# A change to a kernel

A Trainium2 kernel in raw Bass. Each change is traced through the code before it is run; then its result is given, and at the end why.

## The inputs

From the reference program:

~~~python
D_MODEL = 1024
BATCH = 1
SEQ = 1024
DEPTH = 2
GRID_W = 64
CTX_LEN = 256
Q_BLOCK = 128
ROPE_BASE = 10000.0
RMS_EPS = 1e-6
LN_EPS = 1e-5
MLA_HEADS = 8
MLA_Q_LORA = 384
MLA_KV_LORA = 256
MLA_NOPE = 64
MLA_ROPE = 32
MLA_V = 64
MLA_QK = MLA_NOPE + MLA_ROPE
MLA_SCALE = MLA_QK ** -0.5
HEAD_DIM = 64
GQA_HEADS = 8
GQA_KV_HEADS = 2
GQA_GROUP = GQA_HEADS // GQA_KV_HEADS
GQA_SCALE = HEAD_DIM ** -0.5
MIX_WIDTH = MLA_HEADS * MLA_V + GQA_HEADS * HEAD_DIM
IN_SPLITS = (MLA_Q_LORA,
             MLA_Q_LORA + MLA_KV_LORA,
             MLA_Q_LORA + MLA_KV_LORA + MLA_ROPE,
             MLA_Q_LORA + MLA_KV_LORA + MLA_ROPE + GQA_HEADS * HEAD_DIM,
             MLA_Q_LORA + MLA_KV_LORA + MLA_ROPE + (GQA_HEADS + GQA_KV_HEADS) * HEAD_DIM)
IN_COLS = MLA_Q_LORA + MLA_KV_LORA + MLA_ROPE + (GQA_HEADS + 2 * GQA_KV_HEADS) * HEAD_DIM
N_GROUPS = 4
EXPERTS_PER_GROUP = 8
N_EXPERTS = N_GROUPS * EXPERTS_PER_GROUP
TOP_K = 2
D_FF_EXPERT = 512
MOE_BLOCK = 128
def setup_inputs(seed: int = 0) -> dict:
    key = jax.random.key(seed)
    ks = jax.random.split(key, 26)
    f32 = jnp.float32
    L, D = DEPTH, D_MODEL
    def nrm(k, shape, scale):
        return jax.random.normal(k, shape, f32) * scale
    return {
        "x": nrm(ks[0], (BATCH, SEQ, D), 1.0),
        "c": nrm(ks[1], (BATCH, D), 1.0),
        "ctx": nrm(ks[2], (BATCH, CTX_LEN, D), 1.0),
        "c_ctx": nrm(ks[3], (D,), 1.0),
        "w_ada": nrm(ks[4], (L, D, 6 * D), D ** -0.5),
        "b_ada": nrm(ks[5], (L, 6 * D), 0.02),
        "w_in": nrm(ks[6], (L, D, IN_COLS), D ** -0.5),
        "g_q_a": 1.0 + nrm(ks[7], (L, MLA_Q_LORA), 0.02),
        "w_q_b": nrm(ks[8], (L, MLA_Q_LORA, MLA_HEADS * MLA_QK), MLA_Q_LORA ** -0.5),
        "g_kv_a": 1.0 + nrm(ks[9], (L, MLA_KV_LORA), 0.02),
        "w_kv_b": nrm(ks[10], (L, MLA_KV_LORA, MLA_HEADS * (MLA_NOPE + MLA_V)), MLA_KV_LORA ** -0.5),
        "g_gqa_q": 1.0 + nrm(ks[11], (L, HEAD_DIM), 0.02),
        "g_gqa_k": 1.0 + nrm(ks[12], (L, HEAD_DIM), 0.02),
        "w_o": nrm(ks[13], (L, MIX_WIDTH, D), MIX_WIDTH ** -0.5 * BETA),
        "ln1_g": 1.0 + nrm(ks[14], (L, D), 0.02),
        "ln1_b": nrm(ks[15], (L, D), 0.02),
        "w_router_grp": nrm(ks[16], (L, D, N_GROUPS), D ** -0.5),
        "b_router_grp": nrm(ks[17], (L, N_GROUPS), 0.01),
        "w_router_exp": nrm(ks[18], (L, D, N_EXPERTS), D ** -0.5),
        "b_router_exp": nrm(ks[19], (L, N_EXPERTS), 0.01),
        "w_gate": nrm(ks[20], (L, N_EXPERTS, D, D_FF_EXPERT), D ** -0.5),
        "w_up": nrm(ks[21], (L, N_EXPERTS, D, D_FF_EXPERT), D ** -0.5),
        "w_down": nrm(ks[22], (L, N_EXPERTS, D_FF_EXPERT, D), D_FF_EXPERT ** -0.5 * BETA),
        "ln2_g": 1.0 + nrm(ks[23], (L, D), 0.02),
        "ln2_b": nrm(ks[24], (L, D), 0.02),
    }
def setup_inputs(seed=0):
    import zlib
    import numpy as np
    out = dict(_drawn_inputs(seed))
    spreads = {}
    factors = {'ctx': 4.284,
     'g_q_a': 8.0,
     'g_kv_a': 8.0,
     'g_gqa_q': 8.0,
     'g_gqa_k': 8.0,
     'b_router_grp': 8.0,
     'b_router_exp': 6.266}
    for name, (base, spread) in spreads.items():
        noise = np.random.default_rng([zlib.crc32(name.encode()), seed]).standard_normal(out[name].shape)
        drawn = base * np.exp(spread * noise) if base else spread * noise
        out[name] = __import__('jax').numpy.asarray(drawn.astype(out[name].dtype))
    for name, factor in factors.items():
        out[name] = (out[name] * factor).astype(out[name].dtype)
    return out
~~~

## The kernel

This version passes the check below. Parts that the changes do not touch are left out, as marked.

~~~python
import numpy as np
import concourse.bass as bass
from concourse import mybir
from contextlib import ExitStack, contextmanager
F32 = mybir.dt.float32
I32 = mybir.dt.int32
F32R = mybir.dt.float32r
ALU = mybir.AluOpType
ACT = mybir.ActivationFunctionType
AX = mybir.AxisListType
P = 128
D = 1024
# ... lines 13 to 15 left out
KC = D // P
CT = CTX // P
LT = SEQ // P
NT = CT + LT
# ... lines 20 to 24 left out
QK = NOPE + ROPE
# ... lines 26 to 34 left out
NGRP, PER, NE, TOPK, FF = 4, 8, 32, 2, 512
ALPHA = (2.0 * DEPTH) ** 0.25
BIG = 1.0e30
def n_blocks(tiles):
    return (tiles * P * TOPK + NE * (P - 1)) // P
AD_N, AD_Q, AD_K, AD_BUF = 1024, 256, 2, 4
AD_STEPS = DEPTH * 6 * D // AD_N
# ... lines 42 to 47 stand in the diff
    def start(self, base):
        self.base, self.n = base, 0
    def step(self, ins):
        ins.then_inc(self.sem, 1)
        self.n += 1
        return self.base + self.n
# ... lines 54 to 61 stand in the diff
            nc.sync.sem_inc(got[-1], start)
        return got[-1]
    yield new
    nc.clear_and_free_semaphores(got)
    nc.all_engine_barrier()
def projections(nc, A, S, C, R, layer):
# ... lines 68 to 70 left out
    with ExitStack() as cx:
        new_semaphore = cx.enter_context(semaphores(nc))
        def sb(name, shape, dt=F32):
            return cx.enter_context(nc.sbuf_tensor(f"{name}{layer}", shape, dt))
        def sem(name, start=1):
            return new_semaphore(f"{name}{layer}", start)
# ... lines 77 to 111 left out
        if first_layer:
# ... lines 113 to 119 left out
            ad_small, ad_bias, ad_clear, row_clear, silu_done = sem("ad_small"), sem("ad_bias", 0), sem("ad_clear"), sem("row_clear"), sem("silu_done")
# ... lines 121 to 138 left out
        w_loaded, x_loaded, z_loaded = sem("w_loaded"), sem("x_loaded"), [sem(f"z_loaded{n}", 0) for n in range(3)]
        prep = sem("prep", 0)
        t_full, freed, hi_done = sem("t_full"), [sem("freed0"), sem("freed1")], sem("hi_done")
# ... lines 142 to 149 left out
        block = cx.enter_context(nc.Block())
# ... lines 151 to 159 left out
        def _(sp):
# ... lines 161 to 223 left out
        def _(pool):
# ... lines 225 to 300 left out
        def _(act):
# ... lines 302 to 309 left out
            def load_x(t):
                if first_layer:
                    src = A["ctx"][0] if isinstance(t, int) and t < CT else A["x"][0]
                    at = t if isinstance(t, int) and t < CT else t - CT
                else:
                    src, at = S["x_s"], t
# ... lines 316 to 782 left out
def attention(nc, S, C, layer):
    G0 = H_MLA // 2
    first_layer = layer < DEPTH - 1
    U = []
# ... lines 787 to 789 left out
        for half in range(2):
            U.append((pair, CT + half * LT // 2, LT // 2, NT))
    LATENT = [u for u in range(len(U)) if U[u][3] == NT]
# ... lines 793 to 809 left out
        for v, half in ((u + 2, 0), (u + 1, 2)):
# ... lines 811 to 820 left out
    early = [0, 1] if first_layer else [0]
    begun = [(v, s) for v in early for s in range(2 * U[v][2])] + [(LATENT[1], s) for s in range(2)]
    T_BEFORE = {(v, s): early.index(v) for v in early for s in range(2 * U[v][2])}
    T_BEFORE.update({(LATENT[1], s): len(early) for s in range(2)})
    turns = list(early)
# ... lines 826 to 846 left out
    with ExitStack() as cx:
        new_semaphore = cx.enter_context(semaphores(nc))
        def sb(n, shape, dt=F32):
            return cx.enter_context(nc.sbuf_tensor(f"at_{n}{layer}", shape, dt))
        def sem(n):
            return new_semaphore(f"at_{n}{layer}", 0)
# ... lines 853 to 859 left out
        raw = sb("raw", [P, 2, 512])
# ... lines 861 to 877 left out
        block = cx.enter_context(nc.Block())
# ... lines 879 to 882 left out
        def load_q(eng, u, x):
            pair, t0, na, kb, nq = place(u)
            s = u % QR
            if pair < G0:
                src = S["q_mla"][t0:t0 + na, x, :, 2 * pair:2 * pair + 2, :]
                dst = q[0:QK, s, x, 0:na]
            else:
                h = 2 * (pair - G0)
                rows = P if x == 0 else HD
                src = S["q_gqa"][t0:t0 + na, 0:rows, h:h + 2, :]
                dst = q[0:rows, s, x, 0:na]
# ... lines 894 to 898 left out
        def _(sp):
# ... lines 900 to 945 left out
        def _(pe):
# ... lines 947 to 1021 left out
                    ins = nc.tensor.matmul(op[VD * h:VD * h + VD, 0:nq], C["ones"][:, 0:VD], acc[:, u % 2, h, 0:nq], start=True, stop=True)
# ... lines 1023 to 1051 left out
        def _(act):
# ... lines 1053 to 1078 left out
            ones = C["ones"][:, 0:1]
# ... lines 1080 to 1097 left out
        def _(dve):
# ... lines 1099 to 1143 left out
        def _(pool):
# ... lines 1145 to 1178 left out
def pool_rstd(nc, pool, C, mv, veps, rstd, mv_ready, eps_done, rstd_ready, t):
    pool.wait_ge(mv_ready, t + 2)
# ... lines 1181 to 1194 stand in the diff
        def sb(n, shape, dt=F32):
# ... lines 1196 to 1202 stand in the diff
        b_r = sb("b_r", [P, NR])
        bc = sb("bc", [P, 2, 3, D])
# ... lines 1205 to 1223 left out
        w_loaded, o_loaded = [sem(f"w_loaded{p}") for p in range(WP)], [sem(f"o_loaded{b}") for b in range(2)]
        wh_done, wl_done, oh_done, ol_done = sem("wh_done"), sem("wl_done"), sem("oh_done"), sem("ol_done")
        gate_loaded, v_loaded = [[sem(f"{n}_loaded{stream}") for stream in range(2)] for n in ("gate", "v")]
        ln_loaded, r_loaded, x_loaded = sem("ln_loaded"), sem("r_loaded"), sem("x_loaded")
# ... lines 1228 to 1232 left out
        block = cx.enter_context(nc.Block())
        def row(ap, t):
            return ap.rearrange("(t p) n -> t p n", p=P)[t + first]
        @block.sync
        def _(sp):
            def load(t):
# ... lines 1239 to 1245 stand in the diff
                sp.dma_start(tile[(slice(None),) * len(tile.shape)], C["dram"][k]).then_inc(T["loaded"], 16)
# ... lines 1247 to 1252 stand in the diff
                c0 = layer * 6 * D + part * D
                pool.dma_start(bc[:, stream, n, :], S["ada"][stream, c0:c0 + D].partition_broadcast(P)).then_inc(done, 16)
            pool.wait_ge(w_loaded[0], 16)
            pool.dma_start(ln[:, 0, :], A["ln1_g"][layer].partition_broadcast(P)).then_inc(ln_loaded, 16)
            pool.dma_start(ln[:, 1, :], A["ln1_b"][layer].partition_broadcast(P)).then_inc(ln_loaded, 16)
            for stream in streams:
                row_of(stream, 4, 2, v_loaded[stream])
                row_of(stream, 3, 1, v_loaded[stream])
                row_of(stream, 2, 0, gate_loaded[stream])
            pool.dma_start(w_r[:, :, 0:NGRP], A["w_router_grp"][layer].rearrange("(p a) n -> p a n", a=KC)).then_inc(r_loaded, 16)
            pool.dma_start(w_r[:, :, NGRP:NR], A["w_router_exp"][layer].rearrange("(p a) n -> p a n", a=KC)).then_inc(r_loaded, 16)
            pool.dma_start(b_r[:, 0:NGRP], A["b_router_grp"][layer].partition_broadcast(P)).then_inc(r_loaded, 16)
            pool.dma_start(b_r[:, NGRP:NR], A["b_router_exp"][layer].partition_broadcast(P)).then_inc(r_loaded, 16)
            for t in range(n_tiles):
                pool.wait_ge(mv_ready, t + 1)
                nc.gpsimd.tensor_tensor(veps[:, :], mv[:, 1:2], C["eps"][:, 15:16], ALU.add).then_inc(eps_done, 1)
                pool.wait_ge(eps_done, t + 1)
                nc.gpsimd.tensor_tensor(rstd[:, :], veps[:, :], C["mhalf"][:, 0:1], ALU.pow).then_inc(rstd_done, 1)
        @block.scalar
        def _(act):
            def take_o(t):
# ... lines 1274 to 1276 left out
                nc.scalar.activation(oh[:, t % 2], ot[:, t % 2], ACT.Copy).then_inc(oh_done, 1)
            def take_h(t):
                act.wait_ge(t_full, 2 * t + 1)
                if t > 0:
                    act.wait_ge(r_full, t)
                nc.scalar.activation(hT[:, 0:4, :], tp[0][:, :, :], ACT.Copy).then_inc(t_taken, 1)
                act.wait_ge(t_full, 2 * t + 2)
                nc.scalar.activation(hT[:, 4:8, :], tp[1][:, :, :], ACT.Copy).then_inc(t_taken, 1)
            def load_x(t):
                if layer == 0:
                    src = A["ctx"][0].rearrange("(t p) n -> t p n", p=P)[t] if t < n_ctx else A["x"][0].rearrange("(t p) n -> t p n", p=P)[t - n_ctx]
                else:
                    src = row(S["x_s"], t)
                act.dma_start(xt[:, :], src).then_inc(x_loaded, 16)
# ... lines 1291 to 1297 stand in the diff
            for t in range(n_tiles):
                if t > 0:
                    take_h(t - 1)
# ... lines 1301 to 1306 left out
                act.dma_start(row(S["h_s"], t), h[:, :]).then_inc(h_stored, 16)
                act.wait_ge(x1_ready, t + 1)
                act.dma_start(row(S["x_s"], t), x1[:, :]).then_inc(x1_stored, 16)
# ... lines 1310 to 1313 left out
        def _(pe):
# ... lines 1315 to 1319 left out
            def half(t, n):
# ... lines 1321 to 1331 left out
            def route(t):
# ... lines 1333 to 1335 left out
                for k in range(KC):
                    ins = nc.tensor.matmul(rp[:, 0:NR], hT[:, k, :], w_r[:, k, :], start=(k == 0), stop=(k == KC - 1))
# ... lines 1338 to 1345 stand in the diff
                        ins.then_inc(mix_full, 1)
            for t in range(1, n_tiles):
# ... lines 1348 to 1362 left out
        def _(dve):
# ... lines 1364 to 1369 left out
            def norm(t):
# ... lines 1371 to 1399 left out
                if last:
                    nc.vector.scalar_tensor_tensor(z[:, :], u[:, :], mv[:, 0:1], ln[:, 0, :], ALU.subtract, ALU.mult).then_inc(centered, 1)
# ... lines 1402 to 1410 left out
                dve.wait_ge(folded, 3 * n + 3)
# ... lines 1412 to 1418 stand in the diff
            for t in range(n_tiles):
# ... lines 1420 to 1428 left out
                norm(t)
# ... lines 1430 to 1436 stand in the diff
    MAXB = nt
    with ExitStack() as cx:
        new_semaphore = cx.enter_context(semaphores(nc))
        def sb(n, shape, dt=F32):
            return cx.enter_context(nc.sbuf_tensor(f"rt_{n}{layer}", shape, dt))
        def sem(n, start=1):
            return new_semaphore(f"rt_{n}{layer}", start)
        T = tables["tiles"]
        nj = nb + nb % 2 + 2
# ... lines 1446 to 1459 left out
        before = sb("before", [P, nt + 1, NE])
        big = sb("big", [P, NE * max(NE, nj)])
        nbk = sb("nbk", [P, NE])
        endb = sb("endb", [P, NE])
        start = sb("start", [P, NE])
        total = sb("total", [P, NE])
        pos = sb("pos", [P, nt, NE])
# ... lines 1467 to 1473 stand in the diff
        at_slot = sb("at_slot", [P, TOPK, nt, P])
        in_step = sb("in_step", [P, TOPK, nt, nj])
        nobody = sb("nobody", [P, nj])
        ids = cx.enter_context(nc.psum_tensor(f"rt_ids{layer}", [P, 512], F32))
        pp = cx.enter_context(nc.psum_tensor(f"rt_pp{layer}", [P, 512], F32))
# ... lines 1479 to 1489 stand in the diff
            nc.scalar.activation(ex[:, :, :], ex[:, :, :], ACT.Exp).then_inc(exps, 1)
            act.wait_ge(shifted, 3)
            nc.scalar.activation(e2[:, :], e2[:, :], ACT.Exp).then_inc(exps, 1)
        @block.tensor
        def _(pe):
            pe.wait_ge(cnt_ready, 2)
            nc.tensor.matmul(pp[:, 0:(nt + 1) * NE], C["ones"][:, :], before[:, :, :].rearrange("p t e -> p (t e)"), start=True, stop=False)
            nc.tensor.matmul(pp[:, 0:nt * NE], C["tri"][:, :], cnt[:, :, :].rearrange("p t e -> p (t e)"), start=False, stop=True).then_inc(prefix_done, 1)
            pe.wait_ge(slots_ready, 2)
            for k in range(TOPK):
                for t in range(nt):
                    ins = nc.tensor.matmul(ids[:, 0:nj], at_slot[:, k, t, :], in_step[:, k, t, :],
                                           start=(k == 0 and t == 0), stop=(k == TOPK - 1 and t == nt - 1))
            ins.then_inc(ids_done, 1)
        @block.vector
        def _(dve):
# ... lines 1506 to 1515 left out
            lg = LG[:, :, 0:NGRP]
# ... lines 1517 to 1543 left out
            ch.link(V.tensor_scalar(q[:, :], e2[:, :], 1.0, None, ALU.add))
            ch.link(V.reciprocal(m[:, :], q[:, :]))
# ... lines 1546 to 1552 stand in the diff
            ch.link(V.tensor_reduce(nbk[:, :], b3, AX.X, ALU.add))
            b3 = big[:, 0:NE * NE].rearrange("p (e j) -> p e j", e=NE)
            ch.link(V.tensor_tensor(b3, nbk[:, :].unsqueeze(1).to_broadcast([P, NE, NE]), T["upto"][:, :, :], ALU.mult))
            ch.link(V.tensor_reduce(endb[:, :], b3, AX.X, ALU.add))
# ... lines 1557 to 1560 left out
            for k in range(TOPK):
                ch.link(V.tensor_tensor(cnt[:, :, :], pos[:, :, :], e_of[k], ALU.mult))
                ch.link(V.tensor_reduce(dest[:, k, :], cnt[:, :, :], AX.X, ALU.add))
            ch.link(V.tensor_copy(desti[:, :, :], dest[:, :, :]))
            ch.link(V.tensor_single_scalar(desti[:, :, :], desti[:, :, :], P - 1, ALU.bitwise_and))
# ... lines 1566 to 1575 stand in the diff
                            T["slot"][:, :].unsqueeze(1).unsqueeze(1).to_broadcast([P, TOPK, nt, P]), ALU.is_equal)
            ch.link(V.tensor_tensor(in_step[:, :, :, :], dest[:, :, :].unsqueeze(3).to_broadcast([P, TOPK, nt, nj]),
                                    first[:, :].unsqueeze(1).unsqueeze(1).to_broadcast([P, TOPK, nt, nj]), ALU.is_equal))
            V.tensor_tensor(in_step[:, :, :, :], in_step[:, :, :, :],
                            T["row"][:, :, t0:NT].unsqueeze(3).to_broadcast([P, TOPK, nt, nj]), ALU.mult).then_inc(slots_ready, 1)
# ... lines 1581 to 1589 left out
            for k in range(2):
                ch.step(V.tensor_scalar(R["wi"][:, k, 0:nj], again[:, :], T["place"][:, k:k + 1], None, ALU.add))
            ch.step(V.tensor_scalar(R["blk"][:, 0:1], filled, 1.0 / P, None, ALU.mult))
            ch.step(V.tensor_copy(R["blk"][:, 1:nj + 1], expert[:, :]))
# ... lines 1594 to 1617 stand in the diff
        warm = sb("warm", [P, 1])
        hm = sb("hm", [P, FC, P])
# ... lines 1620 to 1622 left out
        tx = [cx.enter_context(nc.psum_tensor(f"ex_tx{b}_{layer}", [P, 4, P], F32)) for b in range(2)]
        th = [cx.enter_context(nc.psum_tensor(f"ex_th{b}_{layer}", [P, 4, P], F32)) for b in range(2)]
# ... lines 1625 to 1663 stand in the diff
                    pool.wait_ge(y_out, 2 * b + 4)
                    pool.indirect_dma_start(S["y_s"][:, :], bass.IndirectOffsetOnAxis(R["dst"][:, b:b + 1], 0), y[:, u, :], None,
                                            bounds_check=TOPK * NT * P - 1, oob_is_err=False).then_inc(y_stored[u], 16)
        @block.sync
        def _(sp):
            n = filled(sp)
            for b in range(nb):
                u = b % 2
                with sp.If(b < n):
                    for p in range(PIECES):
                        sp.wait_ge(raw_full[u][p], 16 * (b // 2 + 2))
                    sp.wait_ge(x_loaded[u], 16 * (b // 2 + 2))
                    sp.wait_ge(y_stored[u], 16 * (b // 2 + 1))
                    sp.sem_inc(y_left, 1)
        @block.tensor
        def _(pe):
            def turn_x(u, loads, k):
                if k == 0:
                    pe.wait_ge(x_loaded[u], 16 * loads)
# ... lines 1683 to 1685 left out
            def turn_h(b, k):
                pe.wait_ge(hm_ready, 2 * b + k + 2)
# ... lines 1688 to 1701 left out
            def down(b, u, k):
# ... lines 1703 to 1706 left out
                for m in range(2):
# ... lines 1708 to 1717 left out
                        ins = nc.tensor.matmul(out, hl[:, 2 * k + c, :], W[0][:, c, cols], start=False, stop=(k == 1 and c == 1))
                    if k == 1:
                        ins.then_inc(y_full, 1)
                    elif m == 1:
                        ins.then_inc(piece_used, 1)
            n = filled(pe)
            turn_x(0, 1, 0)
            turn_x(0, 1, 1)
            with pe.Fori(0, turns) as i:
                for u in range(2):
                    b = 2 * i + u
                    with pe.If(b < n):
                        pe.wait_ge(xl_done, 2 * b + 3)
                        pe.wait_ge(silu_done, b + 1)
                        product(gp, b, u, 0)
                        pe.wait_ge(hm_ready, 2 * b + 1)
# ... lines 1734 to 1740 left out
        @block.scalar
        def _(act):
            def take_x(b, k):
                act.wait_ge(x_turned, 2 * b + k + 2)
                nc.scalar.activation(xh[:, 4 * k:4 * k + 4, :], tx[k][:, :, :], ACT.Copy).then_inc(xh_done, 1)
            def high(u, p, loads, used):
                q = (2 * u + p) % 4
# ... lines 1748 to 1754 stand in the diff
            def out(b, u, m):
# ... lines 1756 to 1764 stand in the diff
                    b = 2 * i + u
                    with act.If(b < n):
                        used = USES * b + 2
                        nc.scalar.activation(warm[:, :], C["ones"][:, 0:1], ACT.Silu)
                        high(u, 4, i + 1, used)
                        act.wait_ge(piece_used, used + 1)
                        act.wait_ge(hm_ready, 2 * b + 1)
                        nc.scalar.activation(sg[:, :], gp[:, :], ACT.Silu).then_inc(silu_done, 1)
                        high(u, 5, i + 1, used + 1)
                        high(1 - u, 0, i + 1 + u, used + 2)
                        take_x(b + 1, 0)
                        take_h(b, 0)
                        take_h(b, 1)
                        take_x(b + 1, 1)
                        high(1 - u, 1, i + 1 + u, used + 3)
                        high(1 - u, 2, i + 1 + u, used + 4)
                        act.wait_ge(y_left, b + 1)
                        out(b, u, 0)
                        act.wait_ge(y_full, 2 * b + 3)
                        high(1 - u, 3, i + 1 + u, None)
                        out(b, u, 1)
        @block.vector
        def _(dve):
            def rest_x(b, k):
                dve.wait_ge(xh_done, 2 * b + k + 2)
                nc.vector.tensor_tensor(xl[:, 4 * k:4 * k + 4, :], tx[k][:, :, :], xh[:, 4 * k:4 * k + 4, :].bitcast(F32),
                                        ALU.subtract).then_inc(xl_done, 1)
            def rest_h(b, k):
                dve.wait_ge(hh_done, 2 * b + k + 2)
                nc.vector.tensor_tensor(hl[:, 2 * k:2 * k + 2, :], th[k][:, 0:2, :], hh[:, 2 * k:2 * k + 2, :].bitcast(F32),
                                        ALU.subtract).then_inc(hl_done, 1)
# ... lines 1796 to 1808 stand in the diff
                    b = 2 * i + u
                    with dve.If(b < n):
                        low(b, u, 4)
                        low(b, u, 5)
                        dve.wait_ge(silu_done, b + 2)
                        dve.wait_ge(piece_used, USES * b + 5)
                        for k in range(2):
                            S2, V2 = (t[:, :].rearrange("p (q c) -> p c q", c=FC)[:, 2 * k:2 * k + 2, :] for t in (sg, vp))
                            nc.vector.tensor_tensor(hm[:, 2 * k:2 * k + 2, :], S2, V2, ALU.mult).then_inc(hm_ready, 1)
# ... lines 1818 to 1825 left out
def combine(nc, A, S, C, R, layer, out):
    t0 = CT
    nt = NT - t0
    with ExitStack() as cx:
        new_semaphore = cx.enter_context(semaphores(nc))
        def sb(n, shape):
            return cx.enter_context(nc.sbuf_tensor(f"cb_{n}{layer}", shape, F32))
        def sem(n):
            return new_semaphore(f"cb_{n}{layer}", 0)
# ... lines 1835 to 1847 left out
        y_loaded, x_loaded = [sem(f"y_loaded{t}") for t in range(nt)], [sem(f"x_loaded{t}") for t in range(nt)]
# ... lines 1849 to 1852 left out
        block = cx.enter_context(nc.Block())
        @block.gpsimd
        def _(pool):
            def spread(t):
                pool.wait_ge(mv_ready, t + 1)
                nc.gpsimd.tensor_tensor(veps[:, :], mv[:, t % 2, 1:2], C["eps"][:, 15:16], ALU.add).then_inc(eps_done, 1)
                pool.wait_ge(eps_done, t + 1)
                nc.gpsimd.tensor_tensor(rstd[:, t % 2:t % 2 + 1], veps[:, :], C["mhalf"][:, 0:1], ALU.pow).then_inc(rstd_done, 1)
            for t in range(nt):
                spread(t)
        @block.sync
        def _(sp):
            ys = S["y_s"].rearrange("(t p k) n -> t p k n", p=P, k=TOPK)
            for t in range(nt):
                sp.dma_start(y[:, t], ys[t + t0]).then_inc(y_loaded[t], 16)
            for t in range(nt):
                sp.wait_ge(x2_ready, t + 1)
                sp.dma_start(out[0].rearrange("(t p) n -> t p n", p=P)[t], x2[:, t % 2, :]).then_inc(out_stored[t % 2], 16)
            for b in range(2):
                sp.wait_ge(out_stored[b], 16 * (nt // 2))
        @block.scalar
        def _(act):
            c0 = layer * 6 * D + 5 * D
            xs = S["x_s"].rearrange("(t p) n -> t p n", p=P)
            act.dma_start(x[:, 0, :], xs[t0]).then_inc(x_loaded[0], 16)
            act.dma_start(bc[:, 0, :], S["ada"][1, c0:c0 + D].partition_broadcast(P)).then_inc(gate_loaded, 16)
            act.dma_start(bc[:, 1, :], A["ln2_g"][layer].partition_broadcast(P)).then_inc(norm_loaded, 16)
            act.dma_start(bc[:, 2, :], A["ln2_b"][layer].partition_broadcast(P)).then_inc(norm_loaded, 16)
            for t in range(1, nt):
                act.dma_start(x[:, t, :], xs[t0 + t]).then_inc(x_loaded[t], 16)
            for t in range(nt):
                for k in range(TOPK):
                    nc.scalar.activation(dg[:, t, k, :], C["ident"][:, :], ACT.Copy, scale=R["wt"][:, k, t:t + 1]).then_inc(weights_spread, 1)
        @block.tensor
        def _(pe):
            for t in range(nt):
                pe.wait_ge(y_loaded[t], 16)
                pe.wait_ge(weights_spread, TOPK * (t + 1))
                if t >= 2:
                    pe.wait_ge(gated, 2 * (t - 1))
                for n in range(2):
                    for k in range(TOPK):
                        ins = nc.tensor.matmul(ps[t % 2][:, n * 512:(n + 1) * 512], dg[:, t, k, :], y[:, t, k, n * 512:(n + 1) * 512],
                                               start=(k == 0), stop=(k == TOPK - 1))
                    ins.then_inc(summed, 1)
        @block.vector
        def _(dve):
# ... lines 1900 to 1915 left out
            def norm(t):
                dve.wait_ge(mv_ready, t + 1)
                nc.vector.scalar_tensor_tensor(z[:, t % 2, :], u[:, t % 2, :], mv[:, t % 2, 0:1], bc[:, 1, :], ALU.subtract, ALU.mult).then_inc(centered, 1)
# ... lines 1919 to 1925 left out
            for t in range(nt):
                norm(t)
# ... lines 1928 to 1934 stand in the diff
    def dram(name, shape):
        S[name] = nc.dram_tensor(name, shape, F32, kind="Internal").ap()
# ... lines 1937 to 1948 left out
    with ExitStack() as cx:
        C = {k: cx.enter_context(nc.sbuf_tensor(f"c_{k}", list(consts[k].shape), F32)) for k in CONSTS}
        C["dram"] = consts
        R = {"lg": cx.enter_context(nc.sbuf_tensor("logits", [P, NT, NGRP + NE], F32)),
             "wt": cx.enter_context(nc.sbuf_tensor("weights", [P, TOPK, NT], F32)),
             "src": cx.enter_context(nc.sbuf_tensor("row_from", [P, NJ], I32)),
             "dst": cx.enter_context(nc.sbuf_tensor("row_to", [P, NJ], I32)),
             "wi": cx.enter_context(nc.sbuf_tensor("piece_of", [P, 2, NJ], I32)),
             "blk": cx.enter_context(nc.sbuf_tensor("blocks", [P, NJ + 1], I32))}
        loaded = cx.enter_context(nc.semaphore("consts_loaded"))
        tables_loaded = cx.enter_context(nc.semaphore("tables_loaded"))
        with nc.Block() as block:
            @block.sync
            def _(sp):
                for k in CONSTS:
                    n = len(consts[k].shape)
                    at = (slice(None),) * n
                    sp.dma_start(C[k][at], consts[k]).then_inc(loaded, 16)
                sp.wait_ge(loaded, 16 * len(CONSTS))
        for layer in range(DEPTH):
            projections(nc, A, S, C, R, layer)
            if stop == "proj":
                return S
# ... lines 1972 to 1986 stand in the diff
        "w_o", "ln1_g", "ln1_b", "w_router_grp", "b_router_grp", "w_router_exp", "b_router_exp",
        "w_gate", "w_up", "w_down", "ln2_g", "ln2_b"]
def constants():
# ... lines 1990 to 1995 left out
    def all_rows(v):
        return np.ascontiguousarray(np.broadcast_to(np.asarray(v, f), (P,) + np.shape(v)))
    c["rev"] = all_rows(np.arange(PER, 0, -1))
# ... lines 1999 to 2012 stand in the diff
        half = dim // 2
        inv = (f(ROPE_BASE) ** (-(np.arange(0, half, 2, dtype=f) / f(half)))).astype(f)
        ang = (rc[:, :, None] * inv).astype(f).astype(np.float64)
# ... lines 2016 to 2024 left out
def kernel(**inputs):
# ... lines 2026 to 2028 left out
    arrays, A, consts = {}, {}, {}
    for name in _INS:
        a = np.ascontiguousarray(inputs[name])
        arrays[f"in_{name}"] = a
        A[name] = nc.dram_tensor(f"in_{name}", a.shape, mybir.dt.from_np(a.dtype), kind="ExternalInput").ap()
    for name, a in constants().items():
        arrays[f"const_{name}"] = a
        consts[name] = nc.dram_tensor(f"const_{name}", a.shape, F32, kind="ExternalInput").ap()
# ... lines 2037 to 2040 left out
~~~

## The check

Each version is built for the chip and then run in the instruction-level simulator with its race detector on. The run must end, and the outputs must be finite and agree with the reference within bounds. A version can fail by a data race, a semaphore race, a deadlock, NaN or inf, wrong values, a read of memory that it has not written, or a refusal by the build. The simulator fills memory that was never written with NaN and refuses most reads of bytes that still belong to an earlier tile.

## Change 1, to the kernel above

~~~diff
--- before.py
+++ after.py
@@ -42,6 +42,31 @@
 NB = n_blocks(NT)
 NJ = NB + NB % 2 + 2
 FAR = 1 << 20
+PK, PIECES = 4, 6
+class Early:
+    def __init__(self, nc, cx, layer):
+        self.nc, self.cx, self.layer = nc, cx, layer
+        self.raw_full = [[nc.alloc_semaphore(f"ex_raw_full{u}{p}{layer}") for p in range(PIECES)] for u in range(2)]
+        self.x_loaded = [nc.alloc_semaphore(f"ex_x_loaded{u}{layer}") for u in range(2)]
+        self.front = self.right("front", [P, 4, PK, FF])
+    def right(self, name, shape):
+        return self.cx.enter_context(self.nc.sbuf_tensor(f"ex_{name}{self.layer}", shape, F32, side="right"))
+    def behind(self):
+        self.back = self.right("back", [P, 2 * PIECES - 4, PK, FF])
+        self.xb = self.right("xb", [P, 2, D])
+    def raw(self, u, p):
+        n = u * PIECES + p
+        return self.front[:, n] if n < 4 else self.back[:, n - 4]
+    def semaphores(self):
+        return [s for u in range(2) for s in self.raw_full[u]] + self.x_loaded
+def first_piece(eng, A, early, u, p):
+    expert = 0 if u == 0 else NE - 1
+    w = A["w_gate" if p < 2 else "w_up" if p < 4 else "w_down"][early.layer, expert]
+    eng.dma_start(early.raw(u, p).rearrange("p a n -> p (a n)"),
+                  w.rearrange("(i k a) n -> k i (a n)", i=P, k=2)[p % 2]).then_inc(early.raw_full[u][p], 16)
+def rows_in(pool, S, R, early, u, b):
+    pool.indirect_dma_start(early.xb[:, u, :], None, S["h_s"][:, :], bass.IndirectOffsetOnAxis(R["src"][:, b:b + 1], 0),
+                            bounds_check=NT * P - 1, oob_is_err=False).then_inc(early.x_loaded[u], 16)
 class Chain:
     def __init__(self, eng, sem):
         self.eng, self.sem, self.base, self.n = eng, sem, 0, 0
@@ -54,8 +79,8 @@
     def link(self, ins):
         self.eng.wait_ge(self.sem, self.step(ins) + 1)
 @contextmanager
-def semaphores(nc):
-    got = []
+def semaphores(nc, taken=()):
+    got = list(taken)
     def new(name, start=1):
         got.append(nc.alloc_semaphore(name))
         if start:
@@ -1181,14 +1206,14 @@
     nc.gpsimd.tensor_tensor(veps[:, :], mv[:, 1:2], C["eps"][:, 15:16], ALU.add).then_inc(eps_done, 1)
     pool.wait_ge(eps_done, t + 2)
     nc.gpsimd.tensor_tensor(rstd[:, :], veps[:, :], C["mhalf"][:, 0:1], ALU.pow).then_inc(rstd_ready, 1)
-def mix_and_route(nc, A, S, C, T, LG, layer):
+def mix_and_route(nc, A, S, C, T, LG, early, layer):
     first = 0 if layer < DEPTH - 1 else CT
     n_tiles = NT - first
     n_ctx = CT - first
     streams = (0, 1) if n_ctx else (1,)
     NR = NGRP + NE
     WP = 4
-    PK = KC // WP
+    PW = KC // WP
     name = f"{layer}"
     with ExitStack() as cx:
         new_semaphore = cx.enter_context(semaphores(nc))
@@ -1196,7 +1221,7 @@
             return cx.enter_context(nc.sbuf_tensor(f"mr_{n}_{name}", shape, dt))
         def sem(n):
             return new_semaphore(f"mr_{n}_{name}", 0)
-        w_o = sb("w_o", [P, KC, D])
+        w_o = early.front[:, :, :, :].rearrange("p a b n -> p (a b n)").rearrange("p (k n) -> p k n", k=KC)
         wh = sb("wh", [P, KC, D], F32R)
         wl = sb("wl", [P, KC, D], F32R)
         w_r = sb("w_r", [P, KC, NR])
@@ -1239,7 +1264,7 @@
                 sp.dma_start(ot[:, t % 2], S["o_s"][t + first]).then_inc(o_loaded[t % 2], 16)
             load(0)
             for p in range(WP):
-                part = slice(p * PK, (p + 1) * PK)
+                part = slice(p * PW, (p + 1) * PW)
                 sp.dma_start(w_o[:, part, :], A["w_o"][layer].rearrange("(a p) n -> p a n", p=P)[:, part, :]).then_inc(w_loaded[p], 16)
             load(1)
             for k, tile in T["tiles"].items():
@@ -1247,6 +1272,10 @@
             for t in range(2, n_tiles):
                 sp.wait_ge(ol_done, t - 1)
                 load(t)
+                if t == 3:
+                    sp.wait_ge(wl_done, WP)
+                    for p in range(4):
+                        first_piece(sp, A, early, 0, p)
         @block.gpsimd
         def _(pool):
             def row_of(stream, part, n, done):
@@ -1291,7 +1320,7 @@
             load_x(0)
             take_o(0)
             for p in range(WP):
-                part = slice(p * PK, (p + 1) * PK)
+                part = slice(p * PW, (p + 1) * PW)
                 act.wait_ge(w_loaded[p], 16)
                 nc.scalar.activation(wh[:, part, :], w_o[:, part, :], ACT.Copy).then_inc(wh_done, 1)
             take_o(1)
@@ -1338,8 +1367,8 @@
                 ins.then_inc(r_full, 1)
             pe.wait_ge(ol_done, 1)
             for k in range(KC):
-                if k % PK == 0:
-                    pe.wait_ge(wl_done, k // PK + 1)
+                if k % PW == 0:
+                    pe.wait_ge(wl_done, k // PW + 1)
                 for n in range(2):
                     ins = product(0, n, k)
                     if k == KC - 1:
@@ -1412,7 +1441,7 @@
             rest_o(0)
             for p in range(WP):
                 dve.wait_ge(wh_done, p + 1)
-                part = slice(p * PK, (p + 1) * PK)
+                part = slice(p * PW, (p + 1) * PW)
                 nc.vector.tensor_tensor(wl[:, part, :], w_o[:, part, :], wh[:, part, :].bitcast(F32), ALU.subtract).then_inc(wl_done, 1)
             rest_o(1)
             dve.wait_ge(ln_loaded, 32)
@@ -1430,7 +1459,7 @@
                 if t > 0:
                     logits(t - 1)
             logits(n_tiles - 1)
-def routing(nc, S, C, tables, R, layer):
+def routing(nc, A, S, C, tables, R, early, layer):
     t0 = 0 if layer < DEPTH - 1 else CT
     nt = NT - t0
     nb = n_blocks(nt)
@@ -1467,7 +1496,6 @@
         dest = sb("dest", [P, TOPK, nt])
         desti = sb("desti", [P, TOPK, nt], I32)
         off = sb("off", [P, TOPK, nt])
-        steps_half = sb("steps_half", [P, 1])
         first = sb("first", [P, nj])
         expert = sb("expert", [P, nj])
         again = sb("again", [P, nj])
@@ -1479,11 +1507,23 @@
         step, shifted, exps = sem("step"), sem("shifted"), sem("exps")
         cnt_ready, prefix_done = sem("cnt_ready"), sem("prefix_done")
         slots_ready, ids_done, begun = sem("slots_ready"), sem("ids_done"), sem("begun", 0)
-        block = cx.enter_context(nc.Block())
+        x_cleared, rows_known = sem("x_cleared", 0), sem("rows_known", 0)
+        block = cx.enter_context(nc.Block(no_gpsimd_drain=True))
         LG = R["lg"][:, t0:NT, :]
         @block.sync
         def _(sp):
             sp.sem_inc(begun, 1)
+            for p in range(4, PIECES):
+                first_piece(sp, A, early, 0, p)
+            for p in range(PIECES):
+                first_piece(sp, A, early, 1, p)
+        @block.gpsimd
+        def _(pool):
+            nc.gpsimd.memset(early.xb[:, :, :], 0.0).then_inc(x_cleared, 1)
+            pool.wait_ge(x_cleared, 1)
+            pool.wait_ge(rows_known, 1)
+            for u in range(2):
+                rows_in(pool, S, R, early, u, u)
         @block.scalar
         def _(act):
             act.wait_ge(shifted, 2)
@@ -1546,7 +1586,7 @@
             ch.link(V.tensor_tensor(R["wt"][:, 0, 0:nt], m[:, :], pstar[:, :], ALU.mult))
             ch.link(V.tensor_tensor(R["wt"][:, 1, 0:nt], R["wt"][:, 0, 0:nt], e2[:, :], ALU.mult))
             dve.wait_ge(prefix_done, 2)
-            ch.link(V.tensor_copy(total[:, :], pp[:, nt * NE:(nt + 1) * NE]))
+            ch.link(V.tensor_tensor(total[:, :], pp[:, nt * NE:(nt + 1) * NE], T["ends"][:, :], ALU.max))
             b3 = big[:, 0:NE * MAXB].rearrange("p (e j) -> p e j", e=NE)
             ch.link(V.tensor_tensor(b3, total[:, :].unsqueeze(2).to_broadcast([P, NE, MAXB]),
                                     T["edges"][:, 0:MAXB].unsqueeze(1).to_broadcast([P, NE, MAXB]), ALU.is_gt))
@@ -1566,10 +1606,7 @@
             ch.link(V.tensor_copy(off[:, :, :], desti[:, :, :]))
             ch.link(V.tensor_tensor(dest[:, :, :], dest[:, :, :], off[:, :, :], ALU.subtract))
             filled = endb[:, NE - 1:NE]
-            ch.link(V.tensor_tensor(again[:, :], T["step_no"][:, 0:nj], filled.to_broadcast([P, nj]), ALU.is_lt))
-            b2 = again[:, :].rearrange("p (j s) -> p s j", s=2)[:, 0, :]
-            ch.link(V.tensor_reduce(steps_half[:, :], b2, AX.X, ALU.add))
-            ch.link(V.scalar_tensor_tensor(first[:, :], T["odd"][:, 0:nj], steps_half[:, 0:1], T["half"][:, 0:nj], ALU.mult, ALU.add))
+            ch.link(V.scalar_tensor_tensor(first[:, :], T["odd"][:, 0:nj], filled, T["half"][:, 0:nj], ALU.mult, ALU.add))
             ch.link(V.tensor_tensor(again[:, :], T["step_no"][:, 0:nj], filled.to_broadcast([P, nj]), ALU.is_ge))
             ch.link(V.scalar_tensor_tensor(first[:, :], again[:, :], float(FAR), first[:, :], ALU.mult, ALU.add))
             V.tensor_tensor(at_slot[:, :, :, :], off[:, :, :].unsqueeze(3).to_broadcast([P, TOPK, nt, P]),
@@ -1594,24 +1631,22 @@
             dve.wait_ge(ids_done, 2)
             ch.link(V.tensor_scalar(nobody[:, :], ids[:, 0:nj], 0.0, float(FAR), ALU.is_equal, ALU.mult))
             ch.link(V.scalar_tensor_tensor(R["dst"][:, 0:nj], ids[:, 0:nj], -1.0, nobody[:, :], ALU.add, ALU.add))
-            ch.link(V.tensor_single_scalar(R["src"][:, 0:nj], R["dst"][:, 0:nj], 1, ALU.arith_shift_right))
-def experts(nc, A, S, C, R, layer):
+            V.tensor_single_scalar(R["src"][:, 0:nj], R["dst"][:, 0:nj], 1, ALU.arith_shift_right).then_inc(rows_known, 1)
+def experts(nc, A, S, C, R, early, layer):
     nb = n_blocks(NT if layer < DEPTH - 1 else LT)
     turns = (nb + 1) // 2
     FC = FF // P
-    PK = 4
     LO0 = 5
-    PIECES, USES = 6, 5
+    USES = 5
     with ExitStack() as cx:
-        new_semaphore = cx.enter_context(semaphores(nc))
+        new_semaphore = cx.enter_context(semaphores(nc, early.semaphores()))
         def sb(n, shape, dt=F32):
             return cx.enter_context(nc.sbuf_tensor(f"ex_{n}{layer}", shape, dt))
         def sem(n, start=1):
             return new_semaphore(f"ex_{n}{layer}", start)
-        wr = sb("wr", [P, 2, PIECES, PK, FF])
         wh = sb("wh", [P, 4, PK, FF], F32R)
         wl = sb("wl", [P, 4, PK, FF], F32R)
-        xb = sb("xb", [P, 2, D])
+        xb, raw_full, x_loaded = early.xb, early.raw_full, early.x_loaded
         xh = sb("xh", [P, KC, P], F32R)
         xl = sb("xl", [P, KC, P], F32R)
         sg = sb("sg", [P, FF])
@@ -1625,39 +1660,28 @@
         gp = cx.enter_context(nc.psum_tensor(f"ex_gp{layer}", [P, FF], F32))
         vp = cx.enter_context(nc.psum_tensor(f"ex_vp{layer}", [P, FF], F32))
         yp = cx.enter_context(nc.psum_tensor(f"ex_yp{layer}", [P, D], F32))
-        raw_full = [[sem(f"raw_full{u}{p}", 0) for p in range(PIECES)] for u in range(2)]
-        x_loaded = [sem(f"x_loaded{u}", 0) for u in range(2)]
         hi_done, lo_done, piece_used = sem("hi_done"), sem("lo_done", LO0), sem("piece_used")
         x_turned, xh_done, xl_done = sem("x_turned"), sem("xh_done"), sem("xl_done")
         silu_done, hm_ready, h_turned, hh_done, hl_done = sem("silu_done"), sem("hm_ready"), sem("h_turned"), sem("hh_done"), sem("hl_done")
         y_full, y_out, y_left = sem("y_full"), sem("y_out", 2), sem("y_left", 2)
         y_stored = [sem(f"y_stored{u}", 0) for u in range(2)]
-        x_cleared = [sem(f"x_cleared{u}") for u in range(2)]
         block = cx.enter_context(nc.Block(no_gpsimd_drain=True))
         def filled(eng):
             return eng.value_load(R["blk"][0:1, 0:1], min_val=1, max_val=nb)
         @block.gpsimd
         def _(pool):
-            def rows_in(u, b):
-                pool.indirect_dma_start(xb[:, u, :], None, S["h_s"][:, :], bass.IndirectOffsetOnAxis(R["src"][:, b:b + 1], 0),
-                                        bounds_check=NT * P - 1, oob_is_err=False).then_inc(x_loaded[u], 16)
             def piece(u, b, p):
                 w = A["w_gate" if p < 2 else "w_up" if p < 4 else "w_down"]
                 w = w.rearrange("l e (r a) n -> (l e r) (a n)", r=2 * P)
-                pool.indirect_dma_start(wr[:, u, p].rearrange("p a n -> p (a n)"), None, w,
+                pool.indirect_dma_start(early.raw(u, p).rearrange("p a n -> p (a n)"), None, w,
                                         bass.IndirectOffsetOnAxis(R["wi"][:, p % 2, b:b + 1], 0),
                                         bounds_check=DEPTH * NE * 2 * P - 1, oob_is_err=False).then_inc(raw_full[u][p], 16)
             n = filled(pool)
-            for u in range(2):
-                pool.wait_ge(x_cleared[u], 2)
-                rows_in(u, u)
-                for p in range(PIECES):
-                    piece(u, u, p)
             for b in range(nb):
                 u = b % 2
                 with pool.If(b < n):
                     pool.wait_ge(x_turned, 2 * b + 3)
-                    rows_in(u, b + 2)
+                    rows_in(pool, S, R, early, u, b + 2)
                     for p in range(PIECES):
                         pool.wait_ge(lo_done, PIECES * b + p + LO0 + 1)
                         piece(u, b + 2, p)
@@ -1748,7 +1772,7 @@
                 act.wait_ge(raw_full[u][p], 16 * loads)
                 if used is not None:
                     act.wait_ge(piece_used, used)
-                nc.scalar.activation(wh[:, q], wr[:, u, p], ACT.Copy).then_inc(hi_done, 1)
+                nc.scalar.activation(wh[:, q], early.raw(u, p), ACT.Copy).then_inc(hi_done, 1)
             def take_h(b, k):
                 act.wait_ge(h_turned, 2 * b + k + 2)
                 nc.scalar.activation(hh[:, 2 * k:2 * k + 2, :], th[k][:, 0:2, :], ACT.Copy).then_inc(hh_done, 1)
@@ -1756,9 +1780,10 @@
                 act.wait_ge(y_full, 2 * b + m + 2)
                 nc.scalar.activation(y[:, u, m * 512:(m + 1) * 512], yp[:, m * 512:(m + 1) * 512], ACT.Copy).then_inc(y_out, 1)
             n = filled(act)
+            high(0, 0, 1, None)
             take_x(0, 0)
             take_x(0, 1)
-            for p in range(4):
+            for p in range(1, 4):
                 high(0, p, 1, None)
             with act.Fori(0, turns) as i:
                 for u in range(2):
@@ -1796,13 +1821,12 @@
             def low(b, u, p):
                 q = (2 * u + p) % 4
                 dve.wait_ge(hi_done, PIECES * b + p + 2)
-                nc.vector.tensor_tensor(wl[:, q], wr[:, u, p], wh[:, q].bitcast(F32), ALU.subtract).then_inc(lo_done, 1)
-            for u in range(2):
-                nc.vector.memset(xb[:, u, :], 0.0).then_inc(x_cleared[u], 1)
+                nc.vector.tensor_tensor(wl[:, q], early.raw(u, p), wh[:, q].bitcast(F32), ALU.subtract).then_inc(lo_done, 1)
             n = filled(dve)
+            low(0, 0, 0)
             rest_x(0, 0)
             rest_x(0, 1)
-            for p in range(4):
+            for p in range(1, 4):
                 low(0, 0, p)
             with dve.Fori(0, turns) as i:
                 for u in range(2):
@@ -1928,7 +1952,7 @@
                 if t + 1 < nt:
                     stats_of(t + 1)
 CONSTS = ("ident", "tri", "ones", "mhalf", "eps")
-TABLES = ("rev", "edges", "upto", "odd", "half", "step_no", "slot", "place", "row")
+TABLES = ("rev", "edges", "upto", "odd", "half", "step_no", "slot", "place", "row", "ends")
 CONSTS = ("ident", "tri", "ones", "mhalf", "eps")
 def backbone(nc, A, consts, out, stop=None):
     S = {}
@@ -1972,15 +1996,18 @@
             attention(nc, S, C, layer)
             if stop == "attn":
                 return S
-            with ExitStack() as tx:
-                tables = {"loaded": tables_loaded, "tiles": {k: tx.enter_context(nc.sbuf_tensor(f"t_{k}{layer}", list(consts[k].shape), F32)) for k in TABLES}}
-                mix_and_route(nc, A, S, C, tables, R["lg"], layer)
-                if stop == "mix":
+            with ExitStack() as lx:
+                early = Early(nc, lx, layer)
+                with ExitStack() as tx:
+                    tables = {"loaded": tables_loaded, "tiles": {k: tx.enter_context(nc.sbuf_tensor(f"t_{k}{layer}", list(consts[k].shape), F32)) for k in TABLES}}
+                    mix_and_route(nc, A, S, C, tables, R["lg"], early, layer)
+                    if stop == "mix":
+                        return S
+                    early.behind()
+                    routing(nc, A, S, C, tables, R, early, layer)
+                if stop == "route":
                     return S
-                routing(nc, S, C, tables, R, layer)
-            if stop == "route":
-                return S
-            experts(nc, A, S, C, R, layer)
+                experts(nc, A, S, C, R, early, layer)
         combine(nc, A, S, C, R, DEPTH - 1, out)
     return S
 _INS = ["x", "c", "ctx", "c_ctx", "w_ada", "b_ada", "w_in", "g_q_a", "w_q_b", "g_kv_a", "w_kv_b", "g_gqa_q", "g_gqa_k",
@@ -1999,14 +2026,15 @@
     c["edges"] = all_rows(P * np.arange(NT))
     step = np.arange(NJ)
     c["step_no"] = all_rows(P * step)
-    c["odd"] = all_rows(P * (step % 2))
-    c["half"] = all_rows(P * (step // 2))
+    c["odd"] = all_rows(step % 2)
+    c["half"] = all_rows(np.where(step % 2 == 0, P * (step // 2), -P * (step // 2 + 1)))
     c["place"] = (2 * i[:, None] + np.arange(2)).astype(f)
     c["slot"] = all_rows(i)
     tok = P * np.arange(NT) + i[:, None]
     c["row"] = (TOPK * tok[:, None, :] + np.arange(TOPK)[:, None] + 1).astype(f)
     e = np.arange(NE)
     c["upto"] = all_rows(e[:, None] >= e[None, :])
+    c["ends"] = all_rows((e == 0) | (e == NE - 1))
     pos = np.arange(SEQ)
     rc = np.stack([pos // GRID_W, pos % GRID_W]).astype(f)
     for name, dim in (("rope_mla", ROPE), ("rope_gqa", HD)):
~~~

### Trace

1. The hunks in order.
   - Globals `PK`, `PIECES`; class `Early` with 14 semaphores (`raw_full`, `x_loaded`) and right-side buffers `front`, `back`, `xb`; helpers `first_piece`, `rows_in`.
   - `semaphores(nc, taken)` seeds `got`.
   - `mix_and_route`: `PK` becomes `PW`; `w_o` becomes a view of `front`; SP issues four piece loads at `t == 3`.
   - `routing`: `steps_half` goes; SP loads eight pieces; Pool clears `xb` and gathers rows for blocks 0 and 1; `total` takes a max with `ends`; `first` has a new formula; the last DVE op increments `rows_known`; the block has no gpsimd drain.
   - `experts`: initial loads and `x_cleared` removed; `wr` becomes `early.raw`; `high(0,0)` and `low(0,0,0)` move to the front.
   - `backbone`: the nesting of `lx`/`tx`. Constants: `odd`, `half`, new `ends`.

2. Buffers. `front` is 4*4*512 = 8192 floats, 32 KiB per partition, exactly the old `w_o` (8*1024). `back` is 8 pieces of 8 KiB, 64 KiB, and `xb` is 8 KiB. In `experts`, 96 + 8 KiB equals the old `wr` plus `xb`. In `routing`, 104 KiB is new, but the largest local tensors for layer 0 (`nb` = 6624//128 = 51, `nj` = 54) are `at_slot` 10 KiB, `big` 6.75 KiB, `in_step` 4.2 KiB, so it fits with much room. In `mix_and_route` only `ends` (128 bytes) is added; the total cannot be formed from the printed lines.

3. Indexing of `raw`. u=0, p=0..3 gives front[0..3]; u=0, p=4,5 gives back[0,1]; u=1 gives n=6..11, back[2..7]. All lie inside 8 slots and do not overlap.

4. Is the early load of `front` ordered behind the readers of `w_o`? ACT reads `w_o` into `wh`, increments `wh_done`; DVE waits `dve.wait_ge(wh_done, p + 1)`, reads `w_o`, increments `wl_done`. SP does `sp.wait_ge(wl_done, WP)` before `first_piece`. Value 4 means all four parts were read by DVE, and by ACT before that. The matmul operands in the printed `wl_done` wait are the split halves; the body of `product` is left out. `t == 3` occurs once, since `n_tiles` is 10 or 8. Before it, `ol_done` 2 is needed, which `rest_o(1)` gives after the `wl` loop; no cycle.

5. Does the direct load put down the same bytes as the indirect one? The old row index is `2*i + k` over `(r a)` with r=256: source row (2i+k)*a + a'. The new pattern "(i k a) n -> k i (a n)" with i=128, k=2 selects i*2a + k*a + a', which is equal. For gate and up a=4, n=512; for `w_down` a=2, n=1024; both give 2048 floats, matching `PK*FF`. Each partition's run is contiguous.

6. Are the experts guessed correctly? Step 0 must be expert 0 and step 1 expert 31. The new `first` is, for even j, 128*(j//2), and for odd j, `filled` - 128*(j//2+1). `filled` is in rows, since `blk` takes `filled/P`. With n=5: j=0..4 give blocks 0,4,1,3,2. With n=6: 0,5,1,4,2,3. Both are permutations, so each used block appears once. Step 0 is block 0 and step 1 is block n-1. `ends` forces the totals of experts 0 and 31 to at least 1, so `is_gt` against edge 0 gives each at least one block. Block 0 is then expert 0's and block n-1 expert 31's. The expert lookup from `first` is left out (1581 to 1589).

7. Can the forced blocks exceed `nb`? A zero total now costs 1 block, against a bound of 127/128; two such add 2/128. Layer 0: (6624+2)/128 = 51.77, still 51. Layer 1: (6112+2)/128 = 47.77, still 47. The `max_val=nb` bound holds. A forced empty block has `ids` 0 throughout, so `dst` is about FAR: the gather skips all rows, `xb` holds zeros from the memset, and the scatter skips all rows.

8. Padding steps: `again*FAR + first` stays far above any block, even with odd `first` negative beforehand, since |first| is a few thousand at most. No match in `in_step`. `again` is written by `is_ge` before that read, so dropping its earlier `is_lt` write leaves no unwritten read; `steps_half` has no printed reader left.

9. Operand legality. `total` takes one PSUM input `pp` and one SBUF input `ends`; the Trainium skill (PSUM page) limits VectorE to one PSUM tensor input, which is respected. `filled` is a [P,1] fp32 pointer scalar. The Pool memset touches only SBUF. `ends` is loaded by the loop over `T["tiles"]`, because `TABLES` feeds `tiles`. The line that waits on `tables_loaded` is left out; whether its count follows the dictionary is not visible.

10. Pool in `routing`: memset, `x_cleared` 1, wait 1, then `rows_known` 1, then two gathers. `rows_known` comes from the DVE write of `src`, whose input `dst` was closed by a `link`. So the indices and the zero fill precede the gathers. `h_s` is written in `mix_and_route` with `h_stored`; the tail that should wait for it is left out (1310 to 1313), but its semaphore is cleared at that exit, before `routing`. Replacing the last `link` leaves `src` covered by the Pool wait, and the chain's own count is already waited through the `dst` link.

11. Do semaphore clears hit increments in flight? `mix_and_route` and `routing` clear only their own `got`; `raw_full` and `x_loaded` enter `got` only in `experts`. `x_cleared` and `rows_known` are both waited by Pool before the block ends. In `experts`, SP waits `16 * (b // 2 + 2)` on every piece and `x_loaded` for each b < n; n is at least 2 by step 6, so both u are covered before the clear.

12. Could two DMAs meet one `raw_full` wait? The first load gives 16. Pool's next load of that slot waits `lo_done` 6 + p for b=0. `lo_done` starts at 5 and the k-th `low` brings it to 5+k; pieces go 0,1,2,3,4,5 in order. Each `low` waits `hi_done`, and that `high` waited for 16. So the second load starts after the first has fully landed. This satisfies the Trainium skill's DMA page, which requires the full count and no overlap on one semaphore. SP and Pool both add to it, but in ordered turns. For `x_loaded`, the reload waits `x_turned` 2b+3, and PE waited for 16 before turning.

13. Start order in `experts`. ACT: high 0, take_x twice, high 1..3. DVE: low 0 (needs `hi_done` 2, from start 1 plus one), rest_x twice, low 1..3. ACT's first step needs only the DMA; DVE's needs only ACT; the x turning needs PE, which needs `x_loaded`. No wait points backwards, and the counts per piece are unchanged.

14. Reuse of memory. `back` and `xb` may cover bytes of finished mix tensors; the release ends in `nc.all_engine_barrier()` before `routing` writes. The tables are freed on the left after `routing`, while the in-flight loads target only right-side buffers that live until `lx` closes. The gather still in flight past the undrained block is met by PE's `x_loaded` wait.

15. Weighing. No printed line gives a fault. The riskiest new access is the overwrite of `w_o` through `front`, closed by `sp.wait_ge(wl_done, WP)`; the riskiest assumption, expert 31 at step 1, is closed by `ends` and the new `half`. What remains unseen includes the mix space total and the `tables_loaded` count. The forecast is a pass.

Verdict before the run: it passes the check (chance of passing: 83 in 100).

### Result

The version failed with a semaphore race.

~~~text
SemaphoreRace: Activation (I-11275) waits for semaphore $119 ex_x_turned0 >= 2, which can be met by SP (I-8433) (incremented it to 1), PE (I-10977) (incremented it to 2) and also by PE (I-10977) (incremented it to 2), PE (I-10981) (incremented it to 3): on hardware the wait may pass after either.
~~~

## Trying a fix

The message says that `take_x(0, 0)`'s wait for 2 can pass on SP's starting increment plus PE's first, or on PE's two alone. The two PE increments are likely those of `turn_x(0, 1, 0)` and `turn_x(0, 1, 1)`. PE's second follows its first but nothing places it after SP's. Before, Pool waited for `x_cleared[u]` at 2, counting a start that SP made after all the others, then gathered; `x_loaded` carried that order to PE. The change dropped `x_cleared` from `experts` and gathers in `routing`, so PE may run before the starts. A repair can put PE's first turn after SP's starts. ACT and DVE repeat increments only behind the x turning, so PE's entry suffices, with a `begun` semaphore as in `routing`.

~~~diff
--- before.py
+++ after.py
@@ -1666,4 +1666,5 @@
         y_full, y_out, y_left = sem("y_full"), sem("y_out", 2), sem("y_left", 2)
         y_stored = [sem(f"y_stored{u}", 0) for u in range(2)]
+        begun = sem("begun", 0)
         block = cx.enter_context(nc.Block(no_gpsimd_drain=True))
         def filled(eng):
@@ -1691,4 +1692,5 @@
         @block.sync
         def _(sp):
+            sp.sem_inc(begun, 1)
             n = filled(sp)
             for b in range(nb):
@@ -1746,4 +1748,5 @@
                         ins.then_inc(piece_used, 1)
             n = filled(pe)
+            pe.wait_ge(begun, 1)
             turn_x(0, 1, 0)
             turn_x(0, 1, 1)
~~~

SP increments `begun` after every start in its own order, so both PE turns follow the start of `x_turned`, and the uncounted increment follows the counted ones. `high(0, 0, 1, None)` still runs early, but the next `hi_done` increment follows `take_x(0, 1)`, and the second `lo_done` one follows `rest_x`. One semaphore replaces the two removed, and SP waits for nothing first, so no deadlock arises. A fault hidden in left-out lines remains the main risk. Chance of passing: 84 in 100.

The patched version stopped with an error in the simulator.

~~~text
RuntimeError: Attempt to update semaphore #102 ex_raw_full000 in software dma but it must start at 0 and instead its value is 16
~~~

### A second try, on top of the first

The first fault no longer shows: Pool got as far as its reloads, and a fault which the first one likely hid now stops the run. The message says that a software DMA met `ex_raw_full000` at 16 where it must start at 0. `first_piece`, called by `sp`, adds that 16 through SP's queue; Pool's `piece(0, 2, 0)` in `experts` is the first software DMA on that semaphore. Before the change Pool made both loads, so it began at 0. The Trainium skill's DMA page asks for 0 at first DMA use. All twelve pieces have the slip; `x_loaded` has Pool's increments alone. SP's loads need semaphores of their own, which keeps them early. `raw_full` then counts one load fewer in `high` and in SP's closing waits.

~~~diff
--- before.py
+++ after.py
@@ -48,4 +48,5 @@
         self.nc, self.cx, self.layer = nc, cx, layer
         self.raw_full = [[nc.alloc_semaphore(f"ex_raw_full{u}{p}{layer}") for p in range(PIECES)] for u in range(2)]
+        self.first_full = [[nc.alloc_semaphore(f"ex_first_full{u}{p}{layer}") for p in range(PIECES)] for u in range(2)]
         self.x_loaded = [nc.alloc_semaphore(f"ex_x_loaded{u}{layer}") for u in range(2)]
         self.front = self.right("front", [P, 4, PK, FF])
@@ -59,10 +60,10 @@
         return self.front[:, n] if n < 4 else self.back[:, n - 4]
     def semaphores(self):
-        return [s for u in range(2) for s in self.raw_full[u]] + self.x_loaded
+        return [s for u in range(2) for s in self.raw_full[u] + self.first_full[u]] + self.x_loaded
 def first_piece(eng, A, early, u, p):
     expert = 0 if u == 0 else NE - 1
     w = A["w_gate" if p < 2 else "w_up" if p < 4 else "w_down"][early.layer, expert]
     eng.dma_start(early.raw(u, p).rearrange("p a n -> p (a n)"),
-                  w.rearrange("(i k a) n -> k i (a n)", i=P, k=2)[p % 2]).then_inc(early.raw_full[u][p], 16)
+                  w.rearrange("(i k a) n -> k i (a n)", i=P, k=2)[p % 2]).then_inc(early.first_full[u][p], 16)
 def rows_in(pool, S, R, early, u, b):
     pool.indirect_dma_start(early.xb[:, u, :], None, S["h_s"][:, :], bass.IndirectOffsetOnAxis(R["src"][:, b:b + 1], 0),
@@ -1698,5 +1699,5 @@
                 with sp.If(b < n):
                     for p in range(PIECES):
-                        sp.wait_ge(raw_full[u][p], 16 * (b // 2 + 2))
+                        sp.wait_ge(raw_full[u][p], 16 * (b // 2 + 1))
                     sp.wait_ge(x_loaded[u], 16 * (b // 2 + 2))
                     sp.wait_ge(y_stored[u], 16 * (b // 2 + 1))
@@ -1773,5 +1774,6 @@
             def high(u, p, loads, used):
                 q = (2 * u + p) % 4
-                act.wait_ge(raw_full[u][p], 16 * loads)
+                act.wait_ge(early.first_full[u][p], 16)
+                act.wait_ge(raw_full[u][p], 16 * loads - 16)
                 if used is not None:
                     act.wait_ge(piece_used, used)
~~~

Pool now meets every `raw_full` at 0, and SP alone increments `first_full`. Load number `loads` of a slot is Pool's number `loads - 1`, so `high` waits for the right one; its first wait is for 0. SP's last waits cover Pool's `b // 2 + 1` loads, and ACT has waited for each `first_full` before the clear because at least two blocks are filled. Twelve more semaphores are the new cost; wrong values or a later race could still show. Chance of passing: 83 in 100.

The patched version passed the check.

The run confirms both patches together; nothing was run on a chip. They cure both faults: PE starts behind SP's starts, and Pool meets `raw_full` at 0. SP's early loads stay. Given up are PE's freedom to turn `xb` before SP's starts and thirteen semaphores per layer: `begun` and the twelve of `first_full`. ACT and DVE keep no `begun` wait. Try 1 guessed, marked as likely, at `turn_x`'s left-out body. The printed lines show no further place to mend.

## Why change 1 failed

For a wait for at least a count, an increment that it did not count but that could help meet it in place of a counted one must be ordered after the wait or after all the increments that it counted. A count of 1 from `sem(name, start=1)` is SP's later `nc.sync.sem_inc(got[-1], start)`, so it is one of the increments that such a wait counts.

The second rule is the second message's: a semaphore must stand at 0 when a software DMA first updates it. Taking turns in order does not meet it. With a semaphore of its own for each early load, Pool's count falls by one load, so the two `raw_full` waits fall by 16.

On a chip this wait looks harmless by the code's arithmetic: without SP's 1, a count of 2 means two PE turns, one more than `take_x(0, 0)` needs. A late start only delays, and SP adds it without waiting for these engines. The message is right that either may pass it.

The trace in hindsight. Step 13 failed. Its close, "No wait points backwards, and the counts per piece are unchanged", answers only for deadlock and totals, and "DVE's needs only ACT" is false, since `hi_done` 2 also counts SP's start. The step took each start of 1 as present when `experts` begins ("from start 1 plus one") and never asked who adds it or what orders it. Step 1 listed the `x_cleared` removal, but no later step asked what Pool's removed wait had ordered.

The printed code showed it: `nc.sync.sem_inc(got[-1], start)` in the helper, and in `routing` a `begun` semaphore that SP increments at the start of its block. Once the Pool wait was gone, `experts` had nothing like it.

The barrier that step 14 rightly names ends an earlier scope. `experts` issues its starts after it, so it does not order them.

Step 12 missed the second fault. It saw that "SP and Pool both add to it, but in ordered turns" and found the rule satisfied. Its order of the two loads holds, but the semaphore must also be at 0 at its first software DMA, and SP's load had left 16. In the patched version the early loads count on `first_full`. Step 12 also took "`lo_done` starts at 5" as present from the outset. Step 15's "No printed line gives a fault" is false for both faults.

To carry over. When a change removes a wait or moves a block's first loads into an earlier phase, check whether that wait also kept the semaphores' start increments, issued by another engine, ahead of increments that a wait counting the start does not count. Where they could help meet that wait in place of the start, those must still come after that wait or after all the increments that it counts. When the moved loads change their issuing queue, check also that each semaphore is still at 0 at its first software DMA.
